# Reordered Vector-engine work at the sub-layer boundaries and in the gMLP gating stage, with a four-slot gating buffer

A Trainium2 kernel in raw Bass, reviewed for correctness before it was run.

## The reference

~~~python
import jax, jax.numpy as jnp
from jax import lax
import numpy as np
D_MODEL = 1024
BATCH = 1
SEQ = 512
DEPTH = 2
N_MIXERS = 2
N_A_LAYERS = (DEPTH + 1) // 2
N_B_LAYERS = DEPTH // 2
D_FF = 2816
CHUNK = 128
A_INNER = D_MODEL
A_GROUPS = 8
A_GROUP_DIM = A_INNER // A_GROUPS
B_HEADS = 16
B_HEAD_DIM = D_MODEL // B_HEADS
Q_BLOCK = 128
RMS_EPS = 1e-6
LN_EPS = 1e-5
kernel_name = "hybrid_gmlp_stickbreak_macaron"
def rms_norm(x, g):
    xf = x.astype(jnp.float32)
    y = xf * lax.rsqrt(jnp.mean(xf * xf, axis=-1, keepdims=True) + RMS_EPS)
    return (y * g.astype(jnp.float32)).astype(x.dtype)
def layer_norm(x, g):
    xf = x.astype(jnp.float32)
    mu = jnp.mean(xf, axis=-1, keepdims=True)
    var = jnp.mean(jnp.square(xf - mu), axis=-1, keepdims=True)
    return ((xf - mu) * lax.rsqrt(var + LN_EPS) * g.astype(jnp.float32)).astype(x.dtype)
def swiglu(x, w_gate, w_up, w_down):
    return (jax.nn.silu(x @ w_gate) * (x @ w_up)) @ w_down
def chunked_gmlp(x, w_in, ln_g, w_s, b_s, w_out):
    bsz, seq, _ = x.shape
    h = jax.nn.gelu(x @ w_in, approximate=False)
    u, v = jnp.split(h, 2, axis=-1)
    v = layer_norm(v, ln_g)
    v = v.reshape(bsz, seq // CHUNK, CHUNK, A_GROUPS, A_GROUP_DIM)
    causal = jnp.tril(jnp.ones((CHUNK, CHUNK), dtype=bool))
    w = jnp.where(causal[None], w_s, 0.0).astype(v.dtype)
    bias = jnp.swapaxes(b_s, 0, 1)[None, None, :, :, None].astype(v.dtype)
    v = jnp.einsum('gts,bcsgd->bctgd', w, v) + bias
    y = u * v.reshape(bsz, seq, A_INNER)
    return y @ w_out
def stick_breaking_attention(x, w_qkv, w_o):
    bsz, seq, _ = x.shape
    qkv = (x @ w_qkv).reshape(bsz, seq, 3, B_HEADS, B_HEAD_DIM)
    q = jnp.moveaxis(qkv[:, :, 0], 1, 2)
    k = jnp.moveaxis(qkv[:, :, 1], 1, 2)
    v = jnp.moveaxis(qkv[:, :, 2], 1, 2)
    scale = B_HEAD_DIM ** -0.5
    outs = []
    for blk in range(seq // Q_BLOCK):
        q0 = blk * Q_BLOCK
        kend = q0 + Q_BLOCK
        qb = q[:, :, q0:kend].astype(jnp.float32)
        kb = k[:, :, :kend].astype(jnp.float32)
        vb = v[:, :, :kend]
        z = jnp.einsum('bhqd,bhkd->bhqk', qb, kb) * scale
        t_idx = q0 + jnp.arange(Q_BLOCK)[:, None]
        s_idx = jnp.arange(kend)[None, :]
        strict = s_idx < t_idx
        log_keep = jnp.where(strict, jax.nn.log_sigmoid(-z), 0.0)
        later = lax.cumsum(log_keep, axis=3, reverse=True) - log_keep
        log_a = jax.nn.log_sigmoid(z) + later
        a = jnp.where(strict, jnp.exp(log_a), 0.0)
        outs.append(jnp.einsum('bhqk,bhkd->bhqd', a.astype(vb.dtype), vb))
    o = jnp.concatenate(outs, axis=2)
    o = jnp.moveaxis(o, 1, 2).reshape(bsz, seq, B_HEADS * B_HEAD_DIM)
    return o @ w_o
def setup_inputs(seed: int = 0) -> dict:
    key = jax.random.key(seed)
    ks = jax.random.split(key, 16)
    f32 = jnp.float32
    def dense(k, shape, fan_in):
        return jax.random.normal(k, shape, f32) * (fan_in ** -0.5)
    x = jax.random.normal(ks[0], (BATCH, SEQ, D_MODEL), f32)
    norm_pre = 1.0 + 0.05 * jax.random.normal(ks[1], (DEPTH, 3, D_MODEL), f32)
    norm_post = 1.0 + 0.05 * jax.random.normal(ks[2], (DEPTH, 3, D_MODEL), f32)
    ffn_w_gate = dense(ks[3], (DEPTH, 2, D_MODEL, D_FF), D_MODEL)
    ffn_w_up = dense(ks[4], (DEPTH, 2, D_MODEL, D_FF), D_MODEL)
    ffn_w_down = dense(ks[5], (DEPTH, 2, D_FF, D_MODEL), D_FF)
    a_w_in = dense(ks[6], (N_A_LAYERS, D_MODEL, 2 * A_INNER), D_MODEL)
    a_ln_g = 1.0 + 0.05 * jax.random.normal(ks[7], (N_A_LAYERS, A_INNER), f32)
    a_w_s = dense(ks[8], (N_A_LAYERS, A_GROUPS, CHUNK, CHUNK), CHUNK)
    a_b_s = 1.0 + 0.1 * jax.random.normal(ks[9], (N_A_LAYERS, A_GROUPS, CHUNK), f32)
    a_w_out = dense(ks[10], (N_A_LAYERS, A_INNER, D_MODEL), A_INNER)
    b_w_qkv = dense(ks[11], (N_B_LAYERS, D_MODEL, 3 * D_MODEL), D_MODEL)
    b_w_o = dense(ks[12], (N_B_LAYERS, D_MODEL, D_MODEL), D_MODEL)
    return {"x": x, "norm_pre": norm_pre, "norm_post": norm_post,
            "ffn_w_gate": ffn_w_gate, "ffn_w_up": ffn_w_up, "ffn_w_down": ffn_w_down,
            "a_w_in": a_w_in, "a_ln_g": a_ln_g, "a_w_s": a_w_s, "a_b_s": a_b_s,
            "a_w_out": a_w_out, "b_w_qkv": b_w_qkv, "b_w_o": b_w_o}
def reference(x, norm_pre, norm_post, ffn_w_gate, ffn_w_up, ffn_w_down,
              a_w_in, a_ln_g, a_w_s, a_b_s, a_w_out, b_w_qkv, b_w_o):
    h = x
    for layer in range(DEPTH):
        f = swiglu(rms_norm(h, norm_pre[layer, 0]),
                   ffn_w_gate[layer, 0], ffn_w_up[layer, 0], ffn_w_down[layer, 0])
        h = h + 0.5 * rms_norm(f, norm_post[layer, 0])
        hn = rms_norm(h, norm_pre[layer, 1])
        if layer % N_MIXERS == 0:
            ia = layer // N_MIXERS
            m = chunked_gmlp(hn, a_w_in[ia], a_ln_g[ia], a_w_s[ia], a_b_s[ia], a_w_out[ia])
        else:
            ib = layer // N_MIXERS
            m = stick_breaking_attention(hn, b_w_qkv[ib], b_w_o[ib])
        h = h + rms_norm(m, norm_post[layer, 1])
        f = swiglu(rms_norm(h, norm_pre[layer, 2]),
                   ffn_w_gate[layer, 1], ffn_w_up[layer, 1], ffn_w_down[layer, 1])
        h = h + 0.5 * rms_norm(f, norm_post[layer, 2])
    return h
_drawn_inputs = setup_inputs
def setup_inputs(seed=0):
    import zlib
    import numpy as np
    out = dict(_drawn_inputs(seed))
    spreads = {}
    factors = {}
    for name, (base, spread) in spreads.items():
        noise = np.random.default_rng([zlib.crc32(name.encode()), seed]).standard_normal(out[name].shape)
        drawn = base * np.exp(spread * noise) if base else spread * noise
        out[name] = __import__('jax').numpy.asarray(drawn.astype(out[name].dtype))
    for name, factor in factors.items():
        out[name] = (out[name] * factor).astype(out[name].dtype)
    return out
~~~

## The kernel before

This version passed the check below.

Parts that the change does not touch are left out, as marked.

~~~python
from contextlib import ExitStack
import concourse.bass as bass
from concourse import mybir
from concourse.alu_op_type import AluOpType as ALU
ACT = mybir.ActivationFunctionType
F32 = mybir.dt.float32
F32R = mybir.dt.float32r
BF16 = mybir.dt.bfloat16
P = 128
DM = 1024
KC = DM // P
T = 512
TT = T // P
DFF = 2816
NF = DFF // P
UNIT = 1024
G = 8
RMS_EPS = 1e-6
LN_EPS = 1e-5
HD = 64
HEAD_PAIRS = 8
QSCALE = HD ** -0.5
MASKED = -1e30
BQ = [0, 128, 256, 256]
BOFF = [0, 512, 896, 1152]
BPOS = [(0, 0), (1, 128), (2, 0), (2, 256)]
AW = 1408
PIECES = [(0, 512, 0, 512), (640, 1536, 512, 1408)]
SUBS = [("ffn", 0, 0), ("gmlp", 0, 0), ("ffn", 0, 1), ("ffn", 1, 0), ("attn", 0, 0), ("ffn", 1, 1)]
PAIRS = {"ffn": NF + NF // 2, "gmlp": 12, "attn": 16}
BASE = [sum(PAIRS[k] for k, _, _ in SUBS[:s]) for s in range(len(SUBS) + 1)]
NPAIR = BASE[-1]
NSUB = len(SUBS)
EARLY = 4
LAG = 2
SUMMED = [7, 5]
HALF = [slice(0, T // 2), slice(T // 2, T)]
A, B = 0, 1
def build(nc, x, norm_pre, norm_post, w_gate, w_up, w_down, a_w_in, a_ln_g, a_w_s, a_b_s, a_w_out,
          b_w_qkv, b_w_o, out):
    ctx = ExitStack()
    with ctx:
        cursor = [(nc.sbuf_base + 31) // 32 * 32]
        def place(name, shape, dt=F32, at=None):
            n = (4 if dt != BF16 else 2)
            for d in shape[1:]:
                n *= d
            if at is None:
                at = cursor[0]
                cursor[0] += (n + 31) // 32 * 32
            return nc.alloc_sbuf_tensor_at(name, shape, dt, offset=at), at + n
        def sb(name, shape, dt=F32):
            return place(name, shape, dt)[0]
        h = sb("h", [P, KC, T])
        xn_hi = sb("xn_hi", [P, KC, T], F32R)
        xn_lo = sb("xn_lo", [P, KC, T], F32R)
        raw = sb("raw", [P, 2, UNIT])
        w_hi = sb("w_hi", [P, 4, UNIT], F32R)
        w_lo = sb("w_lo", [P, 4, UNIT], F32R)
        sqa_at = cursor[0]
        sqa = sb("sqa", [P, T])
        sqb_at = cursor[0]
        sqb = sb("sqb", [P, T])
        diag = sb("diag", [P, TT, P])
        rbc = sb("rbc", [P, T])
        ident = sb("ident", [P, P])
        ones = sb("ones", [P, P])
        neg_tri = sb("neg_tri", [P, P], F32R)
        neg_ones = sb("neg_ones", [P, P], F32R)
        ident_bf = sb("ident_bf", [P, P], BF16)
        mask_bf = sb("mask_bf", [P, 2 * P], BF16)
        NG = 12 * KC + KC
        gcol = sb("gcol", [P, NG])
        std = sb("std", [P, TT])
        rstd = sb("rstd", [P, TT])
        e2 = sb("e2", [P, TT])
        m_mean = sb("m_mean", [P, TT])
        m_root = sb("m_root", [P, TT])
        m_inv = sb("m_inv", [P, TT])
        eps_col = sb("eps_col", [P, 2])
        region = cursor[0]
        m, after_m = place("m", [P, KC, T], at=region)
        sq, after_sq = place("sq", [P, KC, T], at=after_m)
        t1, a1 = place("t1", [P, 2, T], at=region)
        yf, _ = place("yf", [P, 2, T], at=a1)
        hid_hi, a1 = place("hid_hi", [P, NF, T], F32R, at=after_m)
        hid_lo, end_ffn = place("hid_lo", [P, NF, T], F32R, at=a1)
        u, a1 = place("u", [P, KC, T], at=after_m)
        v, a1 = place("v", [P, TT, DM], at=a1)
        y_hi, a1 = place("y_hi", [P, KC, T], F32R, at=a1)
        y_lo, a1 = place("y_lo", [P, KC, T], F32R, at=a1)
        wsT, a1 = place("wsT", [P, G, P], at=a1)
        bias_bc, a1 = place("bias_bc", [P, G, P], at=a1)
        vst, a1 = place("vst", [P, 40], at=a1)
        ws_raw, _ = place("ws_raw", [P, G, P], at=region)
        ut, a1 = place("ut", [P, 2, T], at=region + 4096)
        yt, a1 = place("yt", [P, 2, T], at=a1)
        vsq, _ = place("vsq", [P, DM], at=a1)
        e_t, a1 = place("e_t", [P, 2, AW], at=region)
        p_hi, a1 = place("p_hi", [P, 2, AW], F32R, at=a1)
        p_lo, a1 = place("p_lo", [P, 2, AW], F32R, at=a1)
        assert a1 >= after_sq
        o_hi, a1 = place("o_hi", [P, KC, T], F32R, at=a1)
        o_lo, a1 = place("o_lo", [P, KC, T], F32R, at=a1)
        vt, a1 = place("vt", [P, TT, DM], at=a1)
        qk_hi, a1 = place("qk_hi", [P, 2, 2, T], F32R, at=a1)
        qk_lo, a1 = place("qk_lo", [P, 2, 2, T], F32R, at=a1)
        qy, _ = place("qy", [P, 2, T], at=a1)
        part, end_attn = place("part", [P, EARLY, T], at=a1)
        vp_hi, _ = place("vp_hi", [P, TT, P], F32R, at=sqa_at)
        vp_lo, _ = place("vp_lo", [P, TT, P], F32R, at=sqb_at)
        x_in, _ = place("x_in", [P, TT, DM], at=after_m)
        g_rows, _ = place("g_rows", [P, P], at=after_m + 16384)
        tri_f, _ = place("tri_f", [P, 4, P], at=after_m + 20480)
        o_tok, _ = place("o_tok", [P, TT, DM], at=after_m)
        assert max(end_ffn, end_attn) <= nc.sbuf_usable_end, (end_ffn, end_attn, nc.sbuf_usable_end)
        psum = ctx.enter_context(nc.psum_tensor("psum", [P, 8 * T], F32))
        bank = [psum[:, i * T:(i + 1) * T] for i in range(8)]
        def sem(name):
            return ctx.enter_context(nc.semaphore(name))
        def halves(name):
            return [sem(name + "_a"), sem(name + "_b")]
        x_loaded = halves("x_loaded")
        g_loaded = sem("g_loaded")
        gm_loaded = sem("gm_loaded")
        const_ready = sem("const_ready")
        const2_ready = sem("const2_ready")
        gains_turned = sem("gains_turned")
        x_turned = halves("x_turned")
        gains_ready = sem("gains_ready")
        raw_loaded = [sem("raw_loaded0"), sem("raw_loaded1")]
        hi_ready = sem("hi_ready")
        lo_ready = sem("lo_ready")
        w_used = sem("w_used")
        acc_done = halves("acc_done")
        m_evac = halves("m_evac")
        msq_ready = halves("msq_ready")
        msum_ready = halves("msum_ready")
        mtotal_ready = halves("mtotal_ready")
        mmean_ready = halves("mmean_ready")
        mroot_ready = halves("mroot_ready")
        minv_ready = halves("minv_ready")
        mdiag_ready = halves("mdiag_ready")
# ... lines 144 to 174 left out
        yt_ready = sem("yt_ready")
        ym_ready = sem("ym_ready")
        yhi_ready = sem("yhi_ready")
        ylo_ready = sem("ylo_ready")
        vp_copied = sem("vp_copied")
# ... lines 180 to 224 left out
        COLS = [slice(0, TT // 2), slice(TT // 2, TT)]
        RBANK = [3, 4]
        XBANK = [(4, 5, 6, 7), (2, 3, 4, 5)]
        HB = [0, 6]
        TURN = [5, 6, 7, 0, 1, 2, 3, 4]
# ... lines 230 to 232 left out
        def _(sp):
# ... lines 234 to 240 left out
            def load(n, par, src, view):
                if not (isinstance(n, int) and n < 2):
                    sp.wait_ge(lo_ready, n - 1)
                sp.dma_start(view(raw[:, par, :]), src).then_inc(raw_loaded[par], 16)
# ... lines 245 to 250 left out
            for s, (kind, layer, j) in enumerate(SUBS):
                n0 = 2 * BASE[s]
                if kind == "ffn":
                    gate = w_gate[layer, j].rearrange("(k p) f -> p k f", p=P)
                    up = w_up[layer, j].rearrange("(k p) f -> p k f", p=P)
                    first = 1 if s == 0 else 0
                    for f in range(first):
                        load(n0 + 2 * f, 0, gate[:, :, f * P:(f + 1) * P], by_k)
                        load(n0 + 2 * f + 1, 1, up[:, :, f * P:(f + 1) * P], by_k)
                        load_x(B)
                    with sp.Fori(first, NF) as f:
                        load(n0 + 2 * f, 0, gate[:, :, bass.ds(f * P, P)], by_k)
                        load(n0 + 2 * f + 1, 1, up[:, :, bass.ds(f * P, P)], by_k)
                    n1 = n0 + 2 * NF
# ... lines 265 to 314 left out
        def _(pool):
# ... lines 316 to 350 left out
            for s, (kind, _, _) in enumerate(SUBS):
# ... lines 352 to 356 left out
                if kind == "attn":
# ... lines 358 to 363 left out
                    def stage_v(p):
                        pool.tensor_copy(diag[:, :, :], vt[:, :, bass.ds(p * P, P)]).then_inc(vp_copied, 1)
                        pool.wait_ge(vp_copied, p + 1)
                        pool.tensor_tensor(vp_hi[:, :, :], diag[:, :, :],
                                           ones[:, :].rearrange("p (a n) -> p a n", a=1).broadcast_to([P, TT, P]),
                                           ALU.mult).then_inc(vp_ready, 1)
                        pool.wait_ge(vp_ready, 2 * p + 1)
                        pool.tensor_tensor(vp_lo[:, :, :], diag[:, :, :], vp_hi[:, :, :].bitcast(F32),
# ... lines 372 to 386 left out
        def _(act):
# ... lines 388 to 390 left out
            def split_unit(pair, par, c):
                act.wait_ge(raw_loaded[c], 16 * pair + 16)
                if not (isinstance(pair, int) and pair < 2):
                    act.wait_ge(w_used, 2 * pair + (c - 3))
                act.activation(w_hi[:, 2 * par + c, :], raw[:, c, :], ACT.Copy).then_inc(hi_ready, 1)
            def pre_hi(s, d, half):
                act.wait_ge(h_ready[half], 8 * s + d + 1)
                act.activation(xn_hi[:, d, HALF[half]], h[:, d, HALF[half]], ACT.Copy,
                               scale=gain(True, s, d)).then_inc(xhi_ready[half], 1)
            def pre_squares(s):
# ... lines 401 to 415 left out
            def out_b(s, d):
                wait_out(act, s, d, B)
                act.activation(m[:, d, HALF[B]], bank[d][:, HALF[B]], ACT.Copy)
                out_square(s, d, B)
            def out_root(s, half):
# ... lines 421 to 460 left out
            def start():
# ... lines 462 to 464 left out
                for j in range(KC // 2):
                    act.wait_ge(x_turned[B], j + 1)
                    act.activation(h[:, 2 * j:2 * j + 2, HALF[B]],
                                   bank[XBANK[B][j]][:, :].rearrange("p (c t) -> p c t", c=2),
                                   ACT.Copy).then_inc(h_ready[B], 2)
                for d in range(KC):
                    pre_hi(0, d, B)
# ... lines 472 to 477 left out
            for s, (kind, _, _) in enumerate(SUBS):
# ... lines 479 to 484 left out
                if kind == "ffn":
                    q0 = NF * ffn_index(s)
                    def hidden(f, c, pair):
# ... lines 488 to 493 left out
                        act.wait_ge(y_ready, q0 + f + 1)
                        act.activation(hid_hi[:, bass.ds(f, 1), :], yf[:, c:c + 1, :], ACT.Copy).then_inc(hid_hi_ready, 1)
                    hidden(0, 0, None)
                    hidden(1, 1, b + 3)
                    with act.Fori(1, NF // 2) as i:
                        for c in range(2):
                            hidden(2 * i + c, c, 2 * i + (b + c + 2))
                    last = s == NSUB - 1
                    with act.Fori(0, 4 if last else 5) as i:
                        for c in range(2):
                            split(2 * i + (b + NF + c + 2), (b + c) % 2)
                    if last:
                        split(b + NF + 10, b % 2)
                if kind == "gmlp":
                    def v_gelu(c):
                        act.wait_ge(w_used, 2 * b + (6 if c == 0 else 12))
                        act.wait_ge(rstd_ready, s + 1)
                        for tt in range(TT):
                            act.activation(v[:, tt, c * T:(c + 1) * T], bank[4 + tt][:, :], ACT.Gelu,
                                           scale=rstd[:, tt:tt + 1],
                                           accum_out=vst[:, 4 * c + tt:4 * c + tt + 1]).then_inc(v_ready, 1)
                    def u_gelu(i):
                        for c in range(2):
                            act.wait_ge(ut_ready, 2 * i + c + 1)
                            act.activation(u[:, 2 * i + c, :], ut[:, c, :], ACT.Gelu).then_inc(u_ready, 1)
                    u_gelu(0)
                    split(b + 3, (b + 3) % 2)
                    v_gelu(0)
                    split(b + 4, b % 2)
                    u_gelu(1)
                    split(b + 5, (b + 5) % 2)
                    split(b + 6, b % 2)
                    v_gelu(1)
                    split(b + 7, (b + 7) % 2)
                    act.wait_ge(ln_step, 2)
                    for tt in range(TT):
                        if tt:
                            act.wait_ge(ln_sq, tt)
                        act.activation(vsq[:, :], v[:, tt, :], ACT.Square, bias=vst[:, 12 + tt:13 + tt],
                                       accum_out=vst[:, 16 + tt:17 + tt]).then_inc(ln_sq, 1)
                    act.wait_ge(ln_sq, TT)
                    act.activation(vst[:, 20:24], vst[:, 16:20], ACT.Sqrt, bias=eps_col[:, 1:2],
                                   scale=1.0 / DM).then_inc(ln_std, 1)
                    act.preload_act_table(ACT.Gelu)
                    act.wait_ge(ws_turned, 1)
                    for q in range(2):
                        act.activation(wsT[:, 4 * q:4 * q + 4, :], bank[4 + q][:, :].rearrange("p (g t) -> p g t", g=4),
                                       ACT.Copy).then_inc(ws_ready, 1)
                    def y_high(g):
                        act.wait_ge(ym_ready, g + 1)
                        act.activation(y_hi[:, g, :], yt[:, g % 2, :], ACT.Copy).then_inc(yhi_ready, 1)
                    u_gelu(2)
                    split(b + 8, b % 2)
                    y_high(0)
                    y_high(1)
                    u_gelu(3)
                    split(b + 9, (b + 9) % 2)
                    for g in range(2, G):
                        y_high(g)
                    split(b + 10, b % 2)
                    split(b + 11, (b + 11) % 2)
                    split(b + 12, b % 2)
                if kind == "attn":
                    def v_out(c):
                        act.wait_ge(w_used, 2 * b + (6 if c == 0 else 12))
                        act.wait_ge(rstd_ready, s + 1)
                        for tt in range(TT):
                            act.activation(vt[:, tt, c * T:(c + 1) * T], bank[4 + tt][:, :], ACT.Copy,
                                           scale=rstd[:, tt:tt + 1]).then_inc(v_ready, 1)
                    def qk_high(p, par, c):
                        act.wait_ge(qy_ready, 2 * p + c + 1)
                        act.activation(qk_hi[:, par, c, :], qy[:, c, :], ACT.Copy,
                                       scale=QSCALE if c == 0 else 1.0).then_inc(qk_hi_ready, 1)
                    def keep_exp(n, e):
                        act.wait_ge(z_ready, n + 1)
                        if not (isinstance(n, int) and n < 2):
                            act.wait_ge(alo_ready, n - 1)
                        for p0, p1, s0, s1 in PIECES:
                            act.activation(e_t[:, e, s0:s1], psum[:, Z0[e] + p0:Z0[e] + p1], ACT.Abs).then_inc(e_step, 1)
                        act.wait_ge(e_step, 4 * n + 2)
                        act.activation(e_t[:, e, :], e_t[:, e, :], ACT.Exp, scale=-1.0).then_inc(e_step, 1)
                    def keep_ln(n, e):
                        act.wait_ge(e_step, 4 * n + 3)
                        act.activation(e_t[:, e, :], e_t[:, e, :], ACT.Ln, bias=ones[:, 0:1]).then_inc(e_step, 1)
                    def weights(n, e):
                        act.wait_ge(loga_ready, n + 1)
                        for p0, p1, s0, s1 in PIECES:
                            act.activation(e_t[:, e, s0:s1], psum[:, Z0[e] + p0:Z0[e] + p1], ACT.Exp).then_inc(a_ready, 1)
                    def head_out(n, p, e):
                        act.wait_ge(o_ready, n + 1)
                        rows = slice(HD * e, HD * e + HD)
                        act.activation(o_hi[rows, bass.ds(p, 1), :], bank[6][rows, :].rearrange("p (a n) -> p a n", a=1),
                                       ACT.Copy).then_inc(ohi_ready, 1)
                    def head_pair(p, par, more, last=False):
                        for e in range(2):
                            n = 2 * p + e
                            if not (last and e):
                                keep_exp(n + 1, 1 - e)
                            weights(n, e)
                            if not (last and e):
                                keep_ln(n + 1, 1 - e)
                            if more:
# ... lines 596 to 633 left out
            for q in (0, 1, 2, 3, 5, 7):
                act.wait_ge(out_turned, q + 1)
                act.activation(o_tok[:, q // 2, (q % 2) * T:(q % 2 + 1) * T], bank[TURN[q]][:, :],
                               ACT.Copy).then_inc(out_by_act, 1)
        @block.vector
        def _(dve):
# ... lines 640 to 646 left out
            def pre_lo(s, d, half):
                hs = HALF[half]
                dve.wait_ge(xhi_ready[half], 8 * s + d + 1)
                dve.scalar_tensor_tensor(out=xn_lo[:, d, hs], in0=h[:, d, hs], scalar=gain(True, s, d),
                                         in1=xn_hi[:, d, hs].bitcast(F32), op0=ALU.mult,
                                         op1=ALU.subtract).then_inc(xlo_ready[half], 1)
            def diagonals(inv, tiles):
                for tt in tiles:
                    last = dve.tensor_scalar(diag[:, tt, :], ident[:, :], inv[:, tt:tt + 1], None, ALU.mult)
                return last
            def pre_norm(s):
# ... lines 658 to 669 left out
                if SUBS[s][0] == "ffn":
                    dve.scalar_tensor_tensor(out=e2[:, :], in0=std[:, :], scalar=RMS_EPS, in1=std[:, :],
                                             op0=ALU.mult, op1=ALU.mult).then_inc(e2_ready, 1)
                dve.wait_ge(hbc_ready, s + 1)
                dve.tensor_copy(rbc[:, :], bank[3][:, :]).then_inc(rbc_ready, 1)
            def out_evac(s, d, half):
                hs = HALF[half]
                wait_out(dve, s, d, half)
                if SUBS[s][0] == "attn" and d < EARLY:
                    dve.wait_ge(part_ready, EARLY)
                    dve.tensor_tensor(m[:, d, hs], bank[d][:, hs], part[:, d, hs], ALU.add).then_inc(m_evac[half], 1)
                else:
                    dve.tensor_copy(m[:, d, hs], bank[d][:, hs]).then_inc(m_evac[half], 1)
            def post(s):
                for d in range(KC - 2 if SUBS[s][0] == "attn" else 0, KC):
                    out_evac(s, d, A)
            def out_mean(s, half):
                if SUBS[s][0] == "ffn":
                    cols = COLS[half]
                    dve.wait_ge(mtotal_ready[half], s + 1)
                    dve.wait_ge(e2_ready, ffn_index(s) + 1)
                    dve.scalar_tensor_tensor(out=m_mean[:, cols], in0=bank[2][:, cols], scalar=1.0 / DM, in1=e2[:, cols],
                                             op0=ALU.mult, op1=ALU.add).then_inc(mmean_ready[half], 1)
            def out_inverse(s, half):
                dve.wait_ge(mroot_ready[half], s + 1)
                dve.reciprocal(m_inv[:, COLS[half]], m_root[:, COLS[half]]).then_inc(minv_ready[half], 1)
                dve.wait_ge(minv_ready[half], s + 1)
                diagonals(m_inv, (2 * half, 2 * half + 1)).then_inc(mdiag_ready[half], 1)
            def step(s, d, half):
                hs = HALF[half]
                dve.scalar_tensor_tensor(out=m[:, d, hs], in0=m[:, d, hs], scalar=gain(False, s, d),
                                         in1=bank[RBANK[half]][:, hs], op0=ALU.mult,
                                         op1=ALU.mult).then_inc(applied[half], 1)
                if d < own_adds(s):
                    dve.wait_ge(applied[half], 8 * s + d + 1)
                    dve.tensor_tensor(h[:, d, hs], h[:, d, hs], m[:, d, hs], ALU.add).then_inc(h_ready[half], 1)
            def boundary(s):
                last = s == NSUB
                t = s - 1
                def lo(d, half):
                    if not last:
                        pre_lo(s, d, half)
                out_mean(t, A)
                out_inverse(t, A)
                dve.wait_ge(mbc_ready[A], t + 1)
                for d in range(KC):
                    if d >= LAG:
                        lo(d - LAG, A)
                    step(t, d, A)
                out_mean(t, B)
                out_inverse(t, B)
                lo(6, A)
                dve.wait_ge(mbc_ready[B], t + 1)
                step(t, 0, B)
                lo(7, A)
                step(t, 1, B)
                for d in range(2, KC):
                    lo(d - LAG, B)
                    step(t, d, B)
                if last:
                    return
                b = BASE[s]
                split_unit(b + 1, (b + 1) % 2, 0)
                for d in range(KC - LAG, KC):
                    lo(d, B)
                split_unit(b + 1, (b + 1) % 2, 1)
            def start():
                for j in range(KC // 2):
                    dve.wait_ge(x_turned[A], j + 1)
                    dve.tensor_copy(h[:, 2 * j:2 * j + 2, HALF[A]],
                                    bank[XBANK[A][j]][:, :].rearrange("p (c t) -> p c t", c=2)).then_inc(h_ready[A], 2)
                dve.wait_ge(gains_ready, 1)
                for d in range(4):
                    pre_lo(0, d, A)
                split(0, 0)
                for d in range(4, KC):
                    pre_lo(0, d, A)
                for d in range(KC):
                    pre_lo(0, d, B)
                split(1, 1)
            dve.wait_ge(const_ready, 10)
            dve.tensor_copy(neg_tri[:, :], tri_f[:, 0, :]).then_inc(const2_ready, 1)
            dve.tensor_copy(neg_ones[:, :], tri_f[:, 1, :]).then_inc(const2_ready, 1)
            dve.tensor_copy(mask_bf[:, :], tri_f[:, 2:4, :].rearrange("p a n -> p (a n)")).then_inc(const2_ready, 1)
            dve.tensor_copy(ident_bf[:, :], ident[:, :]).then_inc(const2_ready, 1)
            dve.wait_ge(gains_turned, 1)
            dve.tensor_copy(gcol[:, 0:NG], bank[3][:, 0:NG]).then_inc(gains_ready, 1)
            for s, (kind, _, _) in enumerate(SUBS):
                b = BASE[s]
                if s:
                    boundary(s)
                else:
                    start()
                pre_norm(s)
                dve.wait_ge(rbc_ready, s + 1)
                if kind == "ffn":
                    q0 = NF * ffn_index(s)
                    def hidden(f, c, pair):
                        dve.wait_ge(w_used, 2 * f + (2 * b + 2))
                        dve.tensor_tensor(t1[:, c, :], bank[HB[c]][:, :], rbc[:, :], ALU.mult).then_inc(t1_ready, 1)
                        if pair is not None:
                            split_unit(pair, (b + c) % 2, 0)
                        dve.wait_ge(silu_ready, q0 + f + 1)
                        dve.tensor_tensor(yf[:, c, :], bank[HB[c] + 1][:, :], t1[:, c, :], ALU.mult).then_inc(y_ready, 1)
                        if pair is not None:
                            split_unit(pair, (b + c) % 2, 1)
                        dve.wait_ge(hid_hi_ready, q0 + f + 1)
                        dve.tensor_tensor(hid_lo[:, bass.ds(f, 1), :], yf[:, c:c + 1, :],
                                          hid_hi[:, bass.ds(f, 1), :].bitcast(F32), ALU.subtract).then_inc(hid_lo_ready, 1)
                    hidden(0, 0, None)
                    hidden(1, 1, b + 3)
                    with dve.Fori(1, NF // 2) as i:
                        for c in range(2):
                            hidden(2 * i + c, c, 2 * i + (b + c + 2))
                    last = s == NSUB - 1
                    with dve.Fori(0, 4 if last else 5) as i:
                        for c in range(2):
                            split(2 * i + (b + NF + c + 2), (b + c) % 2)
                    if last:
                        split(b + NF + 10, b % 2)
                if kind == "gmlp":
                    def u_scale(i):
                        pair = b + (0, 3, 6, 7)[i]
                        dve.wait_ge(w_used, 2 * pair + 2)
                        for c in range(2):
                            if i:
                                dve.wait_ge(u_ready, 2 * i + c - 1)
                            dve.tensor_tensor(ut[:, c, :], bank[2 * (i % 2) + c][:, :], rbc[:, :],
                                              ALU.mult).then_inc(ut_ready, 1)
                    def gate_u(g):
                        dve.wait_ge(sp_done, g + 1)
                        dve.wait_ge(gm_loaded, 32)
                        dve.scalar_tensor_tensor(
                            out=yt[:, g % 2, :].rearrange("p (c t) -> p c t", c=TT),
                            in0=bank[4 + g % 4][:, :].rearrange("p (c t) -> p c t", c=TT),
                            scalar=gcol[:, 12 * KC + g:12 * KC + g + 1],
                            in1=bias_bc[:, g:g + 1, :].broadcast_to([P, TT, P]),
                            op0=ALU.mult, op1=ALU.add).then_inc(yt_ready, 1)
                        dve.wait_ge(yt_ready, g + 1)
                        dve.wait_ge(u_ready, g + 1)
                        dve.tensor_tensor(yt[:, g % 2, :], yt[:, g % 2, :], u[:, g, :], ALU.mult).then_inc(ym_ready, 1)
                        dve.wait_ge(yhi_ready, g + 1)
                        dve.tensor_tensor(y_lo[:, g, :], yt[:, g % 2, :], y_hi[:, g, :].bitcast(F32),
                                          ALU.subtract).then_inc(ylo_ready, 1)
                    u_scale(0)
                    split(b + 3, (b + 3) % 2)
                    split(b + 4, b % 2)
                    u_scale(1)
                    split(b + 5, (b + 5) % 2)
                    split(b + 6, b % 2)
                    dve.wait_ge(v_ready, 2 * TT)
                    dve.tensor_tensor(vst[:, 8:12], vst[:, 0:4], vst[:, 4:8], ALU.add).then_inc(ln_step, 1)
                    dve.wait_ge(ln_step, 1)
                    dve.tensor_scalar(vst[:, 12:16], vst[:, 8:12], -1.0 / DM, None, ALU.mult).then_inc(ln_step, 1)
                    split(b + 7, (b + 7) % 2)
                    dve.wait_ge(ln_std, 1)
                    dve.reciprocal(vst[:, 24:28], vst[:, 20:24]).then_inc(ln_step, 1)
                    dve.wait_ge(ln_step, 3)
                    for tt in range(TT):
                        dve.tensor_scalar(v[:, tt, :], v[:, tt, :], vst[:, 12 + tt:13 + tt], vst[:, 24 + tt:25 + tt],
                                          ALU.add, ALU.mult).then_inc(vn_ready, 1)
                    u_scale(2)
                    split(b + 8, b % 2)
                    gate_u(0)
                    gate_u(1)
                    u_scale(3)
                    split(b + 9, (b + 9) % 2)
                    for g in range(2, G):
                        gate_u(g)
                    split(b + 10, b % 2)
                    split(b + 11, (b + 11) % 2)
                    split(b + 12, b % 2)
                if kind == "attn":
                    def qk_out(c, src):
                        dve.tensor_tensor(qy[:, c, :], src[:, :], rbc[:, :], ALU.mult).then_inc(qy_ready, 1)
                    def qk_low(p, par, c):
                        dve.wait_ge(qk_hi_ready, 2 * p + c + 1)
                        dve.scalar_tensor_tensor(
                            out=qk_lo[:, par, c, :], in0=qy[:, c, :], scalar=QSCALE if c == 0 else 1.0,
                            in1=qk_hi[:, par, c, :].bitcast(F32), op0=ALU.mult, op1=ALU.subtract).then_inc(qk_lo_ready, 1)
                    def keep(n, e, between=None):
                        dve.wait_ge(e_step, 4 * n + 4)
                        for p0, p1, s0, s1 in PIECES:
                            dve.scalar_tensor_tensor(out=e_t[:, e, s0:s1], in0=psum[:, Z0[e] + p0:Z0[e] + p1], scalar=0.0,
                                                     in1=e_t[:, e, s0:s1], op0=ALU.max, op1=ALU.add).then_inc(sp_ready, 1)
                        dve.wait_ge(sp_ready, 2 * n + 2)
                        if not (isinstance(n, int) and n < 2):
                            dve.wait_ge(o_ready, n - 1)
                        dve.tensor_copy(p_hi[:, e, :], e_t[:, e, :]).then_inc(sphi_ready, 1)
                        if between:
                            between()
                        dve.wait_ge(sphi_ready, n + 1)
                        dve.tensor_tensor(p_lo[:, e, :], e_t[:, e, :], p_hi[:, e, :].bitcast(F32),
                                          ALU.subtract).then_inc(splo_ready, 1)
                    def weights(n, e):
                        dve.wait_ge(a_ready, 2 * n + 2)
                        dve.tensor_copy(p_hi[:, e, :], e_t[:, e, :]).then_inc(ahi_ready, 1)
                        dve.wait_ge(ahi_ready, n + 1)
                        dve.tensor_tensor(p_lo[:, e, :], e_t[:, e, :], p_hi[:, e, :].bitcast(F32),
                                          ALU.subtract).then_inc(alo_ready, 1)
                    def head_out(n, p, e):
                        dve.wait_ge(ohi_ready, n + 1)
                        rows = slice(HD * e, HD * e + HD)
                        dve.tensor_tensor(o_lo[rows, bass.ds(p, 1), :], bank[6][rows, :].rearrange("p (a n) -> p a n", a=1),
                                          o_hi[rows, bass.ds(p, 1), :].bitcast(F32), ALU.subtract).then_inc(olo_ready, 1)
                    def head_pair(p, par, more, last=False):
                        for e in range(2):
                            n = 2 * p + e
                            weights(n, e)
                            def project_out():
                                if more:
                                    dve.wait_ge(w_used, 2 * p + (2 * b + 13 + e))
                                    qk_out(e, bank[7])
# ... lines 883 to 932 left out
        def _(pe):
# ... lines 934 to 1085 left out
            for s, (kind, _, _) in enumerate(SUBS):
# ... lines 1087 to 1119 left out
                if kind == "gmlp":
# ... lines 1121 to 1150 left out
                    for k in range(6):
                        if k % 2 == 0:
                            split_ready(b + 8 + k // 2)
                        pe.wait_ge(ylo_ready, k + 1)
                        project_unit((b + k // 2) % 2, k % 2, y_hi[:, k, :], y_lo[:, k, :], k == 0,
                                     mixed_free if k == 0 else None)
                    split_ready(b + 11)
                    pe.wait_ge(ylo_ready, KC)
                    project_last(s, (b + 11) % 2, y_hi[:, 6:8, :], y_lo[:, 6:8, :])
                if kind == "attn":
                    mixer_start(s, b, 3 * TT)
                    def scores(n, e, par):
                        if not (isinstance(n, int) and n < 2):
                            pe.wait_ge(a_ready, 2 * n - 2)
                        rows = slice(HD * e, HD * e + HD)
# ... lines 1166 to 1189 left out
                    def weighted(n, p, e):
                        pe.wait_ge(alo_ready, n + 1)
                        pe.wait_ge(vp_ready, 2 * p + 2)
                        if not (isinstance(n, int) and n == 0):
                            pe.wait_ge(olo_ready, n)
                        for i in range(TT):
# ... lines 1196 to 1216 left out
                    def head_pair(p, par, more, last=False):
                        for e in range(2):
                            n = 2 * p + e
                            first = isinstance(n, int) and n == 0
                            if first:
                                log_weights(0, 0)
# ... lines 1223 to 1286 left out
_INS = ["x", "norm_pre", "norm_post", "ffn_w_gate", "ffn_w_up", "ffn_w_down", "a_w_in", "a_ln_g", "a_w_s",
        "a_b_s", "a_w_out", "b_w_qkv", "b_w_o"]
def kernel(**inputs):
# ... lines 1290 to 1295 left out
    for name in _INS:
        a = _np.ascontiguousarray(inputs[name])
        arrays[f"in_{name}_dram"] = a
        args.append(nc.dram_tensor(f"in_{name}_dram", a.shape, _mybir.dt.from_np(a.dtype), kind="ExternalInput").ap())
    args.append(nc.dram_tensor("out_dram", (1, T, DM), F32, kind="ExternalOutput").ap())
# ... lines 1301 to 1304 left out
~~~

## The change

The change aims to keep the Vector engine from idling on short round trips to the Scalar engine. At each boundary, one explicit `ORDER` list replaces the fixed `LAG`. It interleaves residual steps with low-part splits, and it starts the second half's mean and inverse before the first half's splits are finished. In the gMLP, `gate_u` is divided into `gate`, `gated` and `y_low`, and `yt` grows to four slots laid over the dead `vsq`, so that several groups are in flight while the Scalar engine makes `y_hi`.

~~~diff
--- before.py
+++ after.py
@@ -31,9 +31,9 @@
 BASE = [sum(PAIRS[k] for k, _, _ in SUBS[:s]) for s in range(len(SUBS) + 1)]
 NPAIR = BASE[-1]
 NSUB = len(SUBS)
 EARLY = 4
-LAG = 2
+ORDER = "S0 S1 L0 S2 L1 S3 S4 L2 S5 L3 S6 L4 S7 L5 L6 L7".split()
 SUMMED = [7, 5]
 HALF = [slice(0, T // 2), slice(T // 2, T)]
 A, B = 0, 1
 def build(nc, x, norm_pre, norm_post, w_gate, w_up, w_down, a_w_in, a_ln_g, a_w_s, a_b_s, a_w_out,
@@ -93,10 +93,10 @@
         bias_bc, a1 = place("bias_bc", [P, G, P], at=a1)
         vst, a1 = place("vst", [P, 40], at=a1)
         ws_raw, _ = place("ws_raw", [P, G, P], at=region)
         ut, a1 = place("ut", [P, 2, T], at=region + 4096)
-        yt, a1 = place("yt", [P, 2, T], at=a1)
         vsq, _ = place("vsq", [P, DM], at=a1)
+        yt, _ = place("yt", [P, 4, T], at=a1)
         e_t, a1 = place("e_t", [P, 2, AW], at=region)
         p_hi, a1 = place("p_hi", [P, 2, AW], F32R, at=a1)
         p_lo, a1 = place("p_lo", [P, 2, AW], F32R, at=a1)
         assert a1 >= after_sq
@@ -540,16 +540,18 @@
                         act.activation(wsT[:, 4 * q:4 * q + 4, :], bank[4 + q][:, :].rearrange("p (g t) -> p g t", g=4),
                                        ACT.Copy).then_inc(ws_ready, 1)
                     def y_high(g):
                         act.wait_ge(ym_ready, g + 1)
-                        act.activation(y_hi[:, g, :], yt[:, g % 2, :], ACT.Copy).then_inc(yhi_ready, 1)
+                        act.activation(y_hi[:, g, :], yt[:, g % 4, :], ACT.Copy).then_inc(yhi_ready, 1)
                     u_gelu(2)
                     split(b + 8, b % 2)
                     y_high(0)
                     y_high(1)
                     u_gelu(3)
+                    y_high(2)
+                    y_high(3)
                     split(b + 9, (b + 9) % 2)
-                    for g in range(2, G):
+                    for g in range(4, G):
                         y_high(g)
                     split(b + 10, b % 2)
                     split(b + 11, (b + 11) % 2)
                     split(b + 12, b % 2)
@@ -711,28 +713,33 @@
                         pre_lo(s, d, half)
                 out_mean(t, A)
                 out_inverse(t, A)
                 dve.wait_ge(mbc_ready[A], t + 1)
-                for d in range(KC):
-                    if d >= LAG:
-                        lo(d - LAG, A)
-                    step(t, d, A)
-                out_mean(t, B)
-                out_inverse(t, B)
-                lo(6, A)
+                for name in ORDER[:-1]:
+                    d = int(name[1])
+                    if name[0] == "L":
+                        lo(d, A)
+                    else:
+                        step(t, d, A)
+                        if d == KC - 2:
+                            out_mean(t, B)
+                        if d == KC - 1:
+                            out_inverse(t, B)
                 dve.wait_ge(mbc_ready[B], t + 1)
-                step(t, 0, B)
-                lo(7, A)
-                step(t, 1, B)
-                for d in range(2, KC):
-                    lo(d - LAG, B)
-                    step(t, d, B)
+                for name in ORDER[:-2]:
+                    d = int(name[1])
+                    if name[0] == "L":
+                        lo(d, B)
+                    else:
+                        step(t, d, B)
+                        if d == 0:
+                            lo(KC - 1, A)
                 if last:
                     return
                 b = BASE[s]
                 split_unit(b + 1, (b + 1) % 2, 0)
-                for d in range(KC - LAG, KC):
-                    lo(d, B)
+                lo(KC - 2, B)
+                lo(KC - 1, B)
                 split_unit(b + 1, (b + 1) % 2, 1)
             def start():
                 for j in range(KC // 2):
                     dve.wait_ge(x_turned[A], j + 1)
@@ -795,22 +802,24 @@
                             if i:
                                 dve.wait_ge(u_ready, 2 * i + c - 1)
                             dve.tensor_tensor(ut[:, c, :], bank[2 * (i % 2) + c][:, :], rbc[:, :],
                                               ALU.mult).then_inc(ut_ready, 1)
-                    def gate_u(g):
+                    def gate(g):
                         dve.wait_ge(sp_done, g + 1)
                         dve.wait_ge(gm_loaded, 32)
                         dve.scalar_tensor_tensor(
-                            out=yt[:, g % 2, :].rearrange("p (c t) -> p c t", c=TT),
+                            out=yt[:, g % 4, :].rearrange("p (c t) -> p c t", c=TT),
                             in0=bank[4 + g % 4][:, :].rearrange("p (c t) -> p c t", c=TT),
                             scalar=gcol[:, 12 * KC + g:12 * KC + g + 1],
                             in1=bias_bc[:, g:g + 1, :].broadcast_to([P, TT, P]),
                             op0=ALU.mult, op1=ALU.add).then_inc(yt_ready, 1)
+                    def gated(g):
                         dve.wait_ge(yt_ready, g + 1)
                         dve.wait_ge(u_ready, g + 1)
-                        dve.tensor_tensor(yt[:, g % 2, :], yt[:, g % 2, :], u[:, g, :], ALU.mult).then_inc(ym_ready, 1)
+                        dve.tensor_tensor(yt[:, g % 4, :], yt[:, g % 4, :], u[:, g, :], ALU.mult).then_inc(ym_ready, 1)
+                    def y_low(g):
                         dve.wait_ge(yhi_ready, g + 1)
-                        dve.tensor_tensor(y_lo[:, g, :], yt[:, g % 2, :], y_hi[:, g, :].bitcast(F32),
+                        dve.tensor_tensor(y_lo[:, g, :], yt[:, g % 4, :], y_hi[:, g, :].bitcast(F32),
                                           ALU.subtract).then_inc(ylo_ready, 1)
                     u_scale(0)
                     split(b + 3, (b + 3) % 2)
                     split(b + 4, b % 2)
@@ -829,14 +838,27 @@
                         dve.tensor_scalar(v[:, tt, :], v[:, tt, :], vst[:, 12 + tt:13 + tt], vst[:, 24 + tt:25 + tt],
                                           ALU.add, ALU.mult).then_inc(vn_ready, 1)
                     u_scale(2)
                     split(b + 8, b % 2)
-                    gate_u(0)
-                    gate_u(1)
+                    gate(0)
+                    gate(1)
+                    for g in range(2):
+                        gated(g)
+                    for g in range(2):
+                        y_low(g)
                     u_scale(3)
-                    split(b + 9, (b + 9) % 2)
+                    for g in range(2, 6):
+                        gate(g)
+                    gated(2)
+                    gated(3)
                     for g in range(2, G):
-                        gate_u(g)
+                        y_low(g)
+                        if g + 4 < G:
+                            gate(g + 4)
+                        if g + 2 < G:
+                            gated(g + 2)
+                        if g == 3:
+                            split(b + 9, (b + 9) % 2)
                     split(b + 10, b % 2)
                     split(b + 11, (b + 11) % 2)
                     split(b + 12, b % 2)
                 if kind == "attn":
~~~

## The check

The check is the build for the chip, then a run in the instruction-level simulator with its race detector on. The run must end, and the outputs must be finite and agree with the reference within bounds. The ways it can end:

A. it passes
B. a data race: two accesses to the same memory (SBUF, PSUM or DRAM) that nothing orders, a PSUM bank conflict among them
C. a semaphore race: a wait that different increments can meet, or an increment or clear that is not ordered with a wait and can change what the wait sees
D. deadlock or hang: instructions wait on each other for ever, whether the build finds the cycle, the simulator stops, or the run times out
E. NaN or inf turns up in an output or on the way
F. wrong values: finite, but they differ from the reference by more than the check allows
G. a read of memory that was never written or still holds another tile's data, or an access out of bounds
H. the build refuses the kernel: no space, an operand or instruction that the hardware rules do not allow, or a check of the builder such as low-precision accumulation
I. the chip stops the program with an error

## The review, before the run

**Placement of `yt`.** `ut` ends at region+8192. `yt` is 4·512·4 = 8192 bytes, so it ends at region+16384, which is exactly `after_m`, where `u` begins. It does not spill.

`vsq` now shares `yt` slots 0 and 1. The Scalar engine's last `Square` raises `ln_sq` to 4. The `Sqrt` waits on that and raises `ln_std`, and the Vector engine passes `dve.wait_ge(ln_std, 1)` before any `gate`. The overlap is therefore ordered.

`yt` now also covers `m` rows 6 and 7. Evacuation into `m` follows the projection, which waits for `ylo_ready` KC. That comes after every read of `yt`. The earlier boundary's reads of `m` reach `h_ready`, then the xn parts, then the matmuls whose `w_used` the gMLP waits for.

**Slot reuse, `g % 4`.**
- `gate(4)` and `gate(5)` follow `y_low(0)` and `y_low(1)`. `gate(6)` follows `y_low(2)`, and `gate(7)` follows `y_low(3)`.
- Each `y_low(g)` has waited `yhi_ready` g+1, so the Scalar engine's read of the slot is finished.
- The Vector engine's own read in `y_low(2)` is followed directly by `gate(6)` writing the same slot, with only `sp_done` and `gm_loaded` waits between them. This is a write after a read on one in-order engine. Reads stream ahead of the next instruction's writes, so it should be safe.
- The old code had a `yt_ready` wait in that gap, so this is a new reliance on engine order.

**Read-after-write in the gating.** `gated` waits `yt_ready` g+1. `y_low` sees `gated`'s write through `ym_ready` and then `yhi_ready`. All four counters still rise in order of g from one engine each.

**Gating deadlock.**
- Vector: gate 0,1; gated 0,1; low 0,1; `u_scale(3)`; gate 2–5; gated 2,3; low 2; gate 6; gated 4; low 3; gate 7; gated 5; `split(b+9)`; low 4; gated 6; low 5; gated 7; low 6,7.
- Scalar: high 0,1; `u_gelu(3)`; high 2,3; `split(b+9)`; high 4–7.
- High 2,3 need only gated 2,3, which precede low 2. `split(b+9)` on Scalar needs `w_used` up to 2b+16, which is pair 7, and raw data freed by `split(b+8)`. High 4 needs gated 4, which precedes the Vector split.
- Mixing groups 4–7 reuses banks 4–7, so each should need only the `gate` four groups earlier. Every such `gate` comes first. The projection loop with `split_ready(b + 8 + k // 2)` follows the mixing in the Tensor engine's program, so the later `split(b+9)` blocks nothing before it.

**Boundary order.**
- Half A runs `ORDER[:-1]`, giving S0–S7 and L0–L6. L7 of A follows S0 of B.
- Half B runs `ORDER[:-2]`, giving S0–S7 and L0–L5. L6 and L7 sit between the two `split_unit` calls.
- Every L comes after its S, and nothing is missed or doubled. With `s == NSUB`, `lo` does nothing.
- `out_inverse(t, B)` runs after S7 of A, so any `pre_hi` of A ahead of the Scalar engine's root for B can finish.
- L5 and L6 of A still precede `dve.wait_ge(mbc_ready[B], t + 1)`.

`out_mean(t, B)` now runs after S6 of A, before S7 and L4. It hangs if the total for B is ordered behind work that needs S7 or L4 of A, such as the Pool's add for d = 7. B's squares exist well before A's steps end, so that order is unlikely. The Pool's order is not in the excerpt.

**Bank 2.** The earlier read of B's columns is still gated by `mtotal_ready`, and the broadcasts use banks 3 and 4.

**Numerics.** The arithmetic per element and its operands are unchanged.

**Least trusted places:** the same-engine reuse at `gate(g + 4)`, and the moved `out_mean(t, B)`.

Chances: A 76, B 8, C 1, D 8, E 1, F 3, G 1, H 2, I 0.

Forecast: A

## The result

The version failed with a data race.

~~~text
RaceCondition: Single-core race (core 0)
WRITE(yt_89) without proper synchronization with prior op READ(yt_89) which is DVE instruction #264, but this WRITE is only synchronized with DVE instructions through #263.
Prior Instruction I-2967 : DVE TensorTensor wait:S[yhi_ready]>=1 out=[dt.float32r@y_lo_82_set:[[4096, 128], [1, 512]]] in=[dt.float32@yt_89_set:[[2048, 128], [1, 512]], dt.float32@y_hi_81_set:[[4096, 128], [1, 512]]] op=AluOpType.subtract  update:S[ylo_ready]++1
Current Instruction I-2983 : DVE TensorScalarPtr wait:S[gm_loaded]>=32 out=[dt.float32@yt_89_set:[[2048, 128], [1, 512]]] in=[dt.float32@psum_set+2048:[[4096, 128], [1, 512]], dt.float32@gcol_65_set+100:[[104, 128], [1, 1]], dt.float32@bias_bc_84_set+512:[[1024, 128], [0, 4], [1, 128]]] op0=AluOpType.mult reverse0=False op1=AluOpType.add reverse1=False apply_transpose=False is_tensor_scalar_addr=False is_scalar_tensor_tensor=True is_tensor_tensor_scan=False negate_second_output=False  update:S[yt_ready]++1
Prior Instruction Traceback:
  File 
~~~

## The repair

A later version passed the same check. Against the failing version:

~~~diff
--- before.py
+++ after.py
@@ -800,18 +800,20 @@
                         dve.wait_ge(w_used, 2 * pair + 2)
                         for c in range(2):
                             if i:
                                 dve.wait_ge(u_ready, 2 * i + c - 1)
                             dve.tensor_tensor(ut[:, c, :], bank[2 * (i % 2) + c][:, :], rbc[:, :],
                                               ALU.mult).then_inc(ut_ready, 1)
                     def gate(g):
                         dve.wait_ge(sp_done, g + 1)
                         dve.wait_ge(gm_loaded, 32)
+                        if g >= 4:
+                            dve.wait_ge(ylo_ready, g - 3)
                         dve.scalar_tensor_tensor(
                             out=yt[:, g % 4, :].rearrange("p (c t) -> p c t", c=TT),
                             in0=bank[4 + g % 4][:, :].rearrange("p (c t) -> p c t", c=TT),
                             scalar=gcol[:, 12 * KC + g:12 * KC + g + 1],
                             in1=bias_bc[:, g:g + 1, :].broadcast_to([P, TT, P]),
                             op0=ALU.mult, op1=ALU.add).then_inc(yt_ready, 1)
                     def gated(g):
                         dve.wait_ge(yt_ready, g + 1)
                         dve.wait_ge(u_ready, g + 1)
~~~

## Why

**The pair in the message.** The current instruction reads `psum_set+2048`, `gcol_65_set+100` and `bias_bc_84_set+512`. Here 2048/512 is bank 4, 100 is 12·8+4, and 512/128 is 4, so this is `gate(4)`, writing `yt[:, 0, :]`. The prior instruction waits `yhi_ready` >= 1 and writes `y_lo` at offset 0, so it is `y_low(0)`, reading the same slot.

The numbers I-2967 and I-2983 agree if every `wait_ge` takes a number. In program order after `y_low(0)` come:
- `y_low(1)`: 2 numbers
- `u_scale(3)`: 5
- `gate(2)`: 3
- `gate(3)`: 3
- `gate(4)`: 3

The sum is 16.

**Why nothing orders them.** Both run on the Vector engine, and the checker does not take program order on that engine as ordering. It wants a wait between them that implies `y_low(0)` or a later Vector instruction has finished. The waits in that stretch are these:
- `yhi_ready` >= 2 in `y_low(1)`. The Scalar engine raises it after `ym_ready` >= 2, which comes from `gated(1)`. In Vector order `gated(1)` is the instruction just before `y_low(0)`, which fits "through #263" against #264.
- `w_used` for pair b+7, which the message shows did not cover #264, and `u_ready` 5 and 6 from `u_gelu(2)`. The Scalar program places `u_gelu(2)` before `y_high(0)`, so `u_ready` proves nothing about `y_low(0)`.
- `sp_done` 3, 4 and 5 from the Tensor engine. The mixing code is not shown, but the message shows that these waits did not cover #264.
- `gm_loaded`, which is only a DMA.

`y_low(0)` raises `ylo_ready`, and no Vector wait before `gate(4)` looks at that semaphore.

**Why the old code passed.** `gate_u` ran one group at a time over two slots. Between the `y_lo` read of group g and the write of group g+2, `gate_u(g+1)` waited `yt_ready` g+2. That increment came from a Vector instruction after the read, so the wait covered the read. The change splits the routine and batches `gate(2)` to `gate(5)` ahead of `gated(2)`. No wait on a later Vector increment is left between `y_low(0)` and `gate(4)`.

**Other slots.** As far as the printed code shows (the mixing code behind `sp_done` is left out), the same gap stands at `gate(5)` after `y_low(1)`, `gate(6)` after `y_low(2)` and `gate(7)` after `y_low(3)`. The checker stopped at the first pair, so these were not reported.

**The repair.** Two lines do it:

`if g >= 4:`
`dve.wait_ge(ylo_ready, g - 3)`

`ylo_ready` rises once per `y_low`, in order of g, and `SUBS` holds one gMLP. The value g−3 therefore means `y_low(g-4)`, the last reader of the slot, has completed. All four reuses are covered. Each awaited `y_low` stands earlier in the same program, so the wait cannot deadlock. This is a true completion wait: it removes the race and does not merely hide it from the check.

The printed repair changes nothing else, and it passed. The `ORDER` list, the moved `out_mean(t, B)`, the overlay of `yt` on `vsq` and on rows 6 and 7 of `m`, and the moved `y_high` calls are therefore not part of the fault.

**Not settled.** No run shows whether the values would have been wrong without the wait.

## On a chip

Harm is not shown and looks unlikely for the reported pair, because five other Vector instructions stand between the read and the write in a strict FIFO queue. The Trainium skill's page "VectorE: DVE Perf Modes" measures stale same-engine read-after-write without a semaphore, but nothing shown measures a write after a read between two Vector instructions, so the closest reuses, `gate(6)` straight after `y_low(2)` and `gate(7)` straight after `y_low(3)`, are not settled either way.

## The review in hindsight

The review named the cause and chose another letter. It listed "the same-engine reuse at `gate(g + 4)`" as least trusted and noted "The old code had a `yt_ready` wait in that gap, so this is a new reliance on engine order." Just before that note it had closed the point with "Reads stream ahead of the next instruction's writes, so it should be safe." That judges the hardware, while the forecast was about a check with a race detector, and no line of code supported the closure.

For `gate(4)` and `gate(5)` it accepted that they "follow" `y_low(0)` and `y_low(1)`, and used `yhi_ready` only for the Scalar engine's read. It did not look for a wait that covers the Vector engine's own read. Following `yhi_ready` >= 2 back would have ended at `gated(1)`, one instruction short.

The kernel also shows a same-engine hazard other than a read of fresh data that gets a wait: the Scalar engine's repeated `Square` into the scratch `vsq` has `act.wait_ge(ln_sq, tt)` between writes.

The passing repair bears out its conclusions on the boundary order, deadlock and placement; the moved `out_mean(t, B)`, which it left open, did not fail the check.

## What to carry to other kernels

When a fused per-item routine is split and batched, list each reuse of a slot. For each earlier reader, even on the same engine, find the wait that proves that reader finished. Trace the wait back, through other engines where needed, to the latest instruction on the reader's own engine whose completion it proves: if that instruction precedes the reader in the program, the wait proves nothing about the reader. In the runs above, program order on one engine did not satisfy the race detector for a write after a read, and a wait on the reader's own semaphore did.
